# A change to a kernel

A Trainium2 kernel in Tile. Each change is traced through the code before it is run; then its result is given, and at the end why.

## The inputs

From the reference program:

~~~python
D_MODEL = 1024
BATCH = 1
SEQ = 512
DEPTH = 1
GDN_HEADS = 8
GDN_HEAD_DIM = 128
GDN_WIDTH = GDN_HEADS * GDN_HEAD_DIM
GDN_CHUNK = 64
CONV_K = 5
DIL_GROUPS = ((128, 1), (512, 4), (2048, 16))
DIL_N_GROUPS = 3
DIL_HEADS_PER_GROUP = 4
DIL_HEADS = DIL_N_GROUPS * DIL_HEADS_PER_GROUP
DIL_HEAD_DIM = 128
DIL_WIDTH = DIL_HEADS * DIL_HEAD_DIM
DIL_OUT_WIDTH = DIL_HEADS_PER_GROUP * DIL_HEAD_DIM
DIL_BLOCK = 64
REL_BUCKETS = 32
REL_MAX_DIST = 1024
D_FF = 4 * D_MODEL
EPS = 1e-6
NEG = -1e30
C_QA = 0
C_KA = C_QA + GDN_WIDTH
C_VA = C_KA + GDN_WIDTH
C_ZA = C_VA + GDN_WIDTH
C_AF = C_ZA + GDN_WIDTH
C_AB = C_AF + GDN_HEADS
C_BF = C_AB + GDN_HEADS
C_BB = C_BF + GDN_HEADS
C_QB = C_BB + GDN_HEADS
C_KB = C_QB + DIL_WIDTH
C_VB = C_KB + DIL_WIDTH
C_GA = C_VB + DIL_WIDTH
C_GB = C_GA + D_MODEL
IN_COLS = C_GB + D_MODEL
DEPTH_2 = 2
GRID_W = 64
ROPE_THETA = 10000.0
HEAD_DIM = 64
BLOCK = 128
WINDOW = 128
A_HEADS = 6
A_KV_HEADS = 2
B_HEADS = 6
B_KV_HEADS = 2
C_HEADS = 4
def setup_inputs(seed=0):
    out = dict(first_inputs(seed))
    for name, value in second_inputs(seed + 1).items():
        if name != "x":
            out[name + "_2"] = value
    return out
def setup_inputs(seed=0):
    import zlib
    import numpy as np
    out = dict(_drawn_inputs(seed))
    spreads = {}
    factors = {'norm_g_2': 8.0,
     'a_q_norm_2': 8.0,
     'a_k_norm_2': 8.0,
     'b_sink_2': 8.0,
     'c_q_norm_2': 8.0,
     'c_kv_norm_2': 8.0,
     'final_g_2': 2.668}
    for name, (base, spread) in spreads.items():
        noise = np.random.default_rng([zlib.crc32(name.encode()), seed]).standard_normal(out[name].shape)
        drawn = base * np.exp(spread * noise) if base else spread * noise
        out[name] = __import__('jax').numpy.asarray(drawn.astype(out[name].dtype))
    for name, factor in factors.items():
        out[name] = (out[name] * factor).astype(out[name].dtype)
    return out
~~~

## The kernel

This version passes the check below. Parts that the changes do not touch are left out, as marked.

~~~python
import math
from collections import deque
from contextlib import ExitStack
import numpy as np
import concourse.bass as bass
import concourse.tile as tile
from concourse import mybir
F32 = mybir.dt.float32
F32R = mybir.dt.float32r
F16 = mybir.dt.float16
BF16 = mybir.dt.bfloat16
U16 = mybir.dt.uint16
# ... lines 13 to 17 left out
P = 128
S = 512
D = 1024
NT = 4
KD = 8
GH = 8
NEG = -1e30
EPS = 1e-6
MM_NS, TR_NS = 213, 107
SLOT_NS = 24 * MM_NS
# ... lines 28 to 34 stand in the diff
C_AF = 4096
C_QB = C_AF + 32
C_KB = C_QB + 1536
C_VB = C_KB + 1536
C_GA = C_VB + 1536
C_GB = C_GA + 1024
OUT_KS = (((6, 2), (0, 3)), (3, 1), (4, 2))
# ... lines 42 to 44 left out
NZ = sum(k == "z" for p in FILL for k, _ in p)
ROUNDS = (31,) + (20,) * 7 + (12,)
def stream_plan():
# ... lines 48 to 54 left out
    for kind, i in sum(FILL, []):
# ... lines 56 to 82 left out
    for l in range(2):
# ... lines 84 to 89 left out
        for n in range(4):
            for r0, k in OUT_KS[0]:
                plan.append((f"w_out_2.{l}", r0 * P, k, [(n * 256, 256)]))
        plan.append((f"w_out_2.{l}", OUT_KS[1][0] * P, 1, [(0, D)]))
        for n in range(2):
            plan.append((f"w_out_2.{l}", OUT_KS[2][0] * P, OUT_KS[2][1], [(n * 512, 512)]))
# ... lines 96 to 115 left out
def onehot_lines():
    oh = np.zeros((33, 896), np.float32)
    def put(c0, offs, valid, dist):
        for i, (v, r) in enumerate(zip(valid, dist)):
            if v:
                oh[t5_bucket(np.array([r]))[0], c0 + i] = 1.0
            else:
                oh[32, c0 + i] = 1.0
    o0 = np.arange(384) - 191
    put(0, o0, np.abs(o0) <= 64, o0)
    o1 = np.arange(256) - 127
    put(384, o1, np.abs(o1) <= 64, 4 * o1)
    put(640, o1, o1 % 4 == 0, 4 * o1)
# ... lines 129 to 219 left out
class Net:
    def __init__(self, tc, A):
        self.tc, self.nc, self.A = tc, tc.nc, A
# ... lines 223 to 253 left out
    def split_raw(self, raw, f, k, into=None):
        nc = self.nc
        hi, lo = into or self.parts(self.wp, ("whi", "wlo"), self.WB[1])
# ... lines 257 to 262 left out
    def mm3(self, ps, lh, ll, rh, rl, first, last):
        mm = self.nc.tensor.matmul
        mm(ps, lh, rh, start=first, stop=False)
        mm(ps, lh, rl, start=False, stop=False)
        return mm(ps, ll, rh, start=False, stop=last)
    def proj_a(self, act, k=KD):
        hi, lo = self.slot()
        ps = self.pm.tile([P, S], F32, tag="mm", name="mm", bufs=self.MB)
        ah, al = act
        n = hi.shape[-1]
        for i in range(k):
            self.mm3(ps[:n], hi[:, i], lo[:, i], ah[:, i], al[:, i], i == 0, i == k - 1)
        return ps
    def proj_ah(self, act, banks):
        ah, al = act
        sl = [self.slot() for _ in banks]
        for b in range(2):
            c = slice(256 * b, 256 * b + 256)
            for (hi, lo), ps in zip(sl, banks):
                n = hi.shape[-1]
                for i in range(KD):
                    self.mm3(ps[:n, c], hi[:, i], lo[:, i], ah[:, i, c], al[:, i, c], i == 0, i == KD - 1)
# ... lines 285 to 287 left out
    def proj_t(self, act, take):
        ah, al = act
        sl = [self.slot(self.parts(self.yp, ("whi", "wlo"), 1) if i == 3 else None) for i in range(4)]
        wide = [self.tp.tile([P, KD, S], F32R, tag=f"ff{x}", name=f"w{x}", bufs=1).rearrange("p k n -> p (k n)")
                for x in "hl"]
        sl += [self.slot([w[:, i * D:(i + 1) * D] for w in wide]) for i in range(4)]
        def products(t):
            for t, n in ([(0, 0), (1, 0), (0, 1)], [(1, 1)], [(2, 0), (2, 1)], [(3, 0), (3, 1)])[t]:
                c = slice(t * P, (t + 1) * P)
                ps = self.mmbank()
                for q in range(KD):
                    hi, lo = sl[4 * n + q // 2]
                    yield from self.mm3_g(ps, ah[:, q, c], al[:, q, c], hi[:, q % 2], lo[:, q % 2], q == 0, q == KD - 1)
                take(n, t, ps)
        return products
    def proj_b(self, act, n, kk=2, k=KD, tok=None):
        ah, al = act
        pss = [self.pm.tile([P, S], F32, tag="mm", name="mm", bufs=self.MB) for _ in range(NT)]
        for s in range(k // kk):
            hi, lo = self.slot()
            for t in range(NT):
                for i in range(kk):
                    q = s * kk + i
                    self.mm3(pss[t][:, :n], ah[:, q, t * P:(t + 1) * P], al[:, q, t * P:(t + 1) * P],
                             hi[:, i], lo[:, i], q == 0, q == k - 1)
        return pss
    def proj_b2(self, act, sub=None, blocks=((0, 4), (4, 4))):
# ... lines 315 to 317 left out
        for q0, n in blocks:
            hi, lo = self.slot()
            sl += [(q0 + i, hi[:, i], lo[:, i]) for i in range(n)]
        out = []
        for b in range(2):
            ps = self.pm.tile([P, 2, 256], F32, tag="mm", name="mm", bufs=self.MB)
            for j in range(2):
                t = 2 * b + j
                for i, (q, hi, lo) in enumerate(sl):
                    self.mm3(ps[:, j], sub(ah, q, t), sub(al, q, t), hi, lo, i == 0, i == len(sl) - 1)
            out.append(ps)
        return out
    def rsqrt(self, out, in_, scale, eps=EPS):
# ... lines 331 to 333 left out
        nc.vector.tensor_scalar(t[:, :n], in_, scale, eps, ALU.mult, ALU.add)
        nc.gpsimd.tensor_tensor(out, t[:, :n], self.mhalf[:, :n], ALU.pow)
    def split_evict(self, hi, lo, ps, scale):
        nc = self.nc
        nc.scalar.activation(hi, ps, AF.Copy, scale=scale)
        nc.vector.scalar_tensor_tensor(lo, ps, scale, hi.bitcast(F32), ALU.mult, ALU.subtract)
# ... lines 340 to 342 left out
    def row_rstd(self, x, junk):
        nc, sm = self.nc, self.sm
        ss = sm.tile([P, 2], F32, tag="ssq", name="ssq", bufs=8)
        for i in range(2):
            nc.scalar.activation(junk[i], x[:, i * 512:(i + 1) * 512], AF.Square, accum_out=ss[:, i:i + 1])
        r = sm.tile([P, 1], F32, tag="rstd", name="rstd", bufs=8)
        nc.vector.tensor_tensor(r, ss[:, 0:1], ss[:, 1:2], ALU.add)
        self.rsqrt(r, r, 1.0 / D)
        return r
    def norm_T(self, xs, act, gain, pairs=(0, 1)):
        for p in pairs:
            for _ in self.turn_pair([self.normed(xs[t]) for t in (2 * p, 2 * p + 1)], act, gain, p):
                pass
    def normed(self, x):
        xn = self.big("xn")
        r = self.row_rstd(x, (xn[:, 0:512], xn[:, 512:1024]))
        self.nc.vector.tensor_scalar(xn, x, r, None, ALU.mult)
        return xn
    def turn_pair(self, xn, act, gain, p):
        c = slice(256 * p, 256 * p + 256)
        for k in range(0, KD, 2):
            ps = self.trbank()
            for i in range(2):
                for j in range(2):
                    self.transpose(ps[:, i, j * P:(j + 1) * P], xn[j][:, (k + i) * P:(k + i + 1) * P])
# ... lines 368 to 374 stand in the diff
                pass
            done(t)
            xn.append(self.normed(xs[t]))
# ... lines 378 to 385 stand in the diff
        for _ in self.turn_pair(xn[2:], act, gain, 1):
            pass
    def consts(self):
        nc, A, cp = self.nc, self.A, self.cp
        self.mhalf = cp.tile([P, 16], F32, name="mhalf")
        nc.vector.memset(self.mhalf, -0.5)
# ... lines 392 to 394 left out
        nc.sync.dma_start(cf[:, :P], A["cf"][:, :P])
# ... lines 396 to 398 left out
        nc.sync.dma_start(self.colv, A["colv"])
# ... lines 400 to 402 left out
        nc.sync.dma_start(cf[:, P:], A["cf"][:, P:])
        self.rowv = cp.tile([P, 300], F32, name="rowv")
        nc.sync.dma_start(self.rowv, A["rowv"].to_broadcast([P, 300]))
    def gdn_consts(self):
# ... lines 407 to 409 left out
        nc.sync.dma_start(self.sel, self.A["sel"].rearrange("p (t n) -> p t n", t=8))
        self.cu = gp.tile([P, 10, P], U16, name="cu")
        nc.sync.dma_start(self.cu, self.A["cu"].rearrange("p (l n) -> p l n", l=10))
# ... lines 413 to 428 left out
    def gdn_gates(self):
        nc, sm, gp = self.nc, self.sm, self.gp
        ps = self.gates
# ... lines 432 to 442 left out
        nc.vector.tensor_tensor(xg, pt[:, :, 0:16], bc(self.rowv[:, 0:16]), ALU.add)
        tb = st("tb")
        nc.scalar.activation(tb, pt[:, :, 16:32], AF.Tanh, scale=0.5)
        nc.vector.scalar_tensor_tensor(ab, xg, -1.0, xg, ALU.mult, ALU.max)
        nc.scalar.activation(e, ab, AF.Exp, scale=-1.0)
        nc.vector.tensor_scalar(d, e, 2.0, None, ALU.add)
# ... lines 449 to 452 left out
        for k in (13, 11, 9, 7, 5, 3):
            nc.vector.scalar_tensor_tensor(p, p, 1.0 / k, u, ALU.add, ALU.mult)
        nc.vector.scalar_tensor_tensor(p, p, 1.0, e, ALU.add, ALU.mult)
        nc.vector.tensor_scalar(rl, xg, 0.0, None, ALU.max)
        nc.vector.scalar_tensor_tensor(p, p, 2.0, rl, ALU.mult, ALU.add)
# ... lines 458 to 462 left out
        g, self.beta, self.nbeta = lay("g_dec"), lay("beta"), lay("nbeta")
        for dr in range(2):
            nc.vector.tensor_copy(g[:, dr], p[:, :, dr * GH:(dr + 1) * GH])
            nc.vector.tensor_scalar(self.beta[:, dr], tb[:, :, dr * GH:(dr + 1) * GH], 0.5, 0.5, ALU.mult, ALU.add)
        nc.vector.tensor_scalar(self.nbeta, self.beta, -1.0, None, ALU.mult)
        gh, gl = lay("g_hi", F32R), lay("g_lo", F32R)
# ... lines 469 to 475 stand in the diff
        g2 = g.rearrange("p d t h -> p d (t h)")
        for dr in range(2):
            nc.tensor.matmul(pc[:, 0, dr], self.inclT[dr], g2[:, dr], start=True, stop=True)
            nc.tensor.matmul(pc[:, 1, dr], cf["ls" if dr == 0 else "us"], g2[:, dr], start=True, stop=True)
            nc.tensor.matmul(pc[:, 2, dr], self.ones, g2[:, dr], start=True, stop=True)
# ... lines 481 to 487 left out
    def conv_silu(self, ps, ti, out):
# ... lines 489 to 493 left out
        nc.scalar.activation(acc, ps, AF.Copy, scale=w[:, 2:3])
        for k in (0, 1, 3, 4):
            a, b = max(0, 2 - k), S - max(0, k - 2)
            nc.vector.scalar_tensor_tensor(acc[:, a:b], cp[:, a + k - 2:b + k - 2], w[:, k:k + 1], acc[:, a:b],
                                           ALU.mult, ALU.add)
        nc.scalar.activation(cp, acc, AF.Tanh, scale=0.5)
        nc.vector.scalar_tensor_tensor(out, cp, 1.0, acc, ALU.add, ALU.mult)
    def apsum(self, tag, name, shape=(P, S)):
        return (self.pt if tag == "pt" else self.pa).tile(list(shape), F32, tag=tag, name=name, bufs=self.AB[tag])
    def ipsum(self, name, dt=F32):
        return self.pi.tile([P, NT, P], dt, tag="i", name=name, bufs=2)
    def spsum(self, name, shape=(P, NT, P)):
        return self.ps.tile(list(shape), F32, tag="s", name=name, bufs=2)
    def fpsum(self, name, shape=(P, NT, P), dt=F32):
        return self.pf.tile(list(shape), dt, tag="f", name=name, bufs=2)
    def mm3_g(self, ps, lh, ll, rh, rl, first, last):
        mm = self.nc.tensor.matmul
        t = MM_NS * rh.shape[-1] // S
        mm(ps, lh, rh, start=first, stop=False)
        yield t
        mm(ps, lh, rl, start=False, stop=False)
        yield t
        mm(ps, ll, rh, start=False, stop=last)
        yield t
# ... lines 518 to 522 left out
    def proj_a_g(self, act):
        hi, lo = self.slot()
        self.ahead()
        ps = self.mmbank()
        ah, al = act
        for i in range(KD):
            yield from self.mm3_g(ps, hi[:, i], lo[:, i], ah[:, i], al[:, i], i == 0, i == KD - 1)
        return ps
    def proj_b2_g(self, act, out, sub=None, blocks=((0, 4), (4, 4))):
# ... lines 532 to 534 left out
        for q0, n in blocks:
            hi, lo = self.slot()
            sl += [(q0 + i, hi[:, i], lo[:, i]) for i in range(n)]
        self.ahead()
        self.ahead(False)
        for b in range(2):
            ps = self.pm.tile([P, 2, 256], F32, tag="mm", name="mm", bufs=self.MB)
            for j in range(2):
                t = 2 * b + j
                for i, (q, hi, lo) in enumerate(sl):
                    yield from self.mm3_g(ps[:, j], sub(ah, q, t), sub(al, q, t), hi, lo, i == 0, i == len(sl) - 1)
# ... lines 546 to 550 left out
    def after(self, gen, lag=None):
# ... lines 552 to 556 left out
    def fill_one(self):
        t = 0
        while self.main and not t and self.scans >= self.main[0][0]:
            c = next(self.main[0][1], None)
# ... lines 561 to 578 left out
    def pump(self, ns):
        done = 0
# ... lines 581 to 586 left out
    def drive(self, pace, *chains):
        live = list(chains)
        while live:
            done = 0
            for g in list(live):
                while True:
                    with self.tc.high_priority():
                        r = next(g, None)
                    if r is None:
                        live.remove(g)
                    if r != 0:
                        break
                    done += self.fill_one()
            done += self.pump(pace() - done)
            self.filled += done
    def gdn_proj(self, h):
        nc, tp = self.nc, self.tp
# ... lines 604 to 606 left out
        def done():
            st["left"] -= 1
        def squares(ps, i):
            jk = tp.tile([P, P], F32, tag="jk", name="jk", bufs=1)
# ... lines 611 to 650 left out
        nc, tp = self.nc, self.tp
# ... lines 652 to 673 left out
        nc, tp = self.nc, self.tp
# ... lines 675 to 680 left out
    def gdn_inverse(self, nts, ntls):
        nc, tp = self.nc, self.tp
        D2 = range(2)
        h16 = lambda n, b=4: tp.tile([P, NT, P], F16, tag=n, name=n, bufs=b)
        xs, ys = [h16("x") for _ in D2], [h16("y", 3) for _ in D2]
# ... lines 686 to 785 left out
        nc, tp, sm = self.nc, self.tp, self.sm
# ... lines 787 to 861 left out
        self.main, self.small, self.count, self.scans, self.sts = deque(), deque(), 0, 0, {}
# ... lines 863 to 892 left out
        ps = yield from self.proj_a_g(self.hT)
# ... lines 894 to 896 left out
    def dil_consts(self, dram):
        nc, tp = self.nc, self.tp
        scr = tp.tile([P, 5, S], F32, tag="qkd", name="dscr", bufs=1).rearrange("p a n -> p (a n)")
        relb, oh = scr[0:33, 0:12], scr[0:33, 12:908]
# ... lines 901 to 918 left out
        nc, tp = self.nc, self.tp
# ... lines 920 to 927 left out
    def dil_head(self, hh, part, d):
        nc, tp = self.nc, self.tp
        if part == "a":
            assert len(self.skew) == 4
            k0 = d["k0"] = tp.tile([P, S + P], F32, tag="k0", name="k0", bufs=1)
            nc.gpsimd.memset(k0[:, 0:64], 0.0)
            nc.gpsimd.memset(k0[:, S + 64:S + P], 0.0)
            d["qk"] = tp.tile([P, 5, S], F32, tag="qkd", name="qkd", bufs=1)
        k0, qk = d["k0"], d["qk"]
# ... lines 937 to 960 left out
        nc, tp, sm, cf = self.nc, self.tp, self.sm, self.cf
# ... lines 962 to 995 left out
    def dil_weights(self, hh, ex, stats, v0, v12):
        nc, tp, sm, cf = self.nc, self.tp, self.sm, self.cf
# ... lines 998 to 1012 left out
        for z in range(2):
# ... lines 1014 to 1017 left out
            nc.vector.tensor_tensor(ea, st[:, 0], mx, ALU.subtract)
            nc.vector.tensor_tensor(eb, o[:, 0], mx, ALU.subtract)
# ... lines 1020 to 1023 left out
            nc.vector.tensor_tensor(mx, mx, eb, ALU.add)
# ... lines 1025 to 1029 left out
        for z in (1, 0):
            v = v0 if z == 0 else v12
            pt = tp.tile([P, NT, 2, P], F32, tag="ptd", name="ptd", bufs=1)
            for b in range(2):
                ps = self.fpsum("ptp", (P, 2, 2, P))
                yield from self.transposes_g([(ps[:, j, kb], ex[z][:, 2 * b + j, kb * P:(kb + 1) * P])
# ... lines 1036 to 1048 left out
            else:
                nc.vector.tensor_tensor(o12, po.rearrange("p t n -> p (t n)"), o12, ALU.add)
                nc.sync.dma_start(self.obT[hh], o12)
    def rms_add(self, y, x, post, junk):
        nc = self.nc
        r = self.row_rstd(y, (junk[:, 0:512], junk[:, 512:1024]))
        for i, eng in enumerate((nc.gpsimd, nc.vector)):
            c = slice(i * 512, (i + 1) * 512)
            nc.vector.scalar_tensor_tensor(y[:, c], y[:, c], r, post[:, c], ALU.mult, ALU.mult)
            eng.tensor_tensor(x[:, c], x[:, c], y[:, c], ALU.add)
    def big(self, name):
        return self.np.tile([P, D], F32, tag="p4", name=name, bufs=self.NB)
    def merge(self, mg):
        nc, tp = self.nc, self.tp
        acts = []
        for n, src in ((GH, self.oaT), (4, self.obT)):
            hi, lo = (tp.tile([P, n, S], F32R, name=f"o{n}_{x}") for x in "hl")
            for i in range(n):
# ... lines 1067 to 1074 left out
                nc.vector.tensor_tensor(lo[:, i], r, hi[:, i].bitcast(F32), ALU.subtract)
            acts.append((hi, lo))
        for d in range(KD):
            ts_ = []
            for _ in range(2):
                ps = self.proj_a(self.hT)
                g = tp.tile([P, S], F32, tag="gate", name="gate", bufs=6)
                nc.scalar.activation(g, ps, AF.Tanh, scale=0.5)
                ts_.append(g)
            for i, k in enumerate((GH, 4)):
                ps = self.proj_a(acts[i], k)
                nc.vector.scalar_tensor_tensor(ts_[i], ts_[i], 1.0, ps, ALU.add, ALU.mult)
            nc.gpsimd.tensor_tensor(ts_[0], ts_[0], ts_[1], ALU.add)
            nc.scalar.activation(mg[0][:, d], ts_[0], AF.Copy, scale=0.5)
            nc.vector.scalar_tensor_tensor(mg[1][:, d], ts_[0], 0.5, mg[0][:, d].bitcast(F32), ALU.mult, ALU.subtract)
    def post_row(self, i, pool, tag="post", bufs=1):
        t = pool.tile([P, D], F32, tag=tag, name="post", bufs=bufs)
        self.nc.sync.dma_start(t, self.A["post"][i:i + 1].to_broadcast([P, D]))
        return t
    def rows4(self, name, pool):
        return [pool.tile([P, D], F32, tag="y", name=name, bufs=NT) for _ in range(NT)]
    def norm_tiles(self, name):
        return tuple(self.np.tile([P, KD, S], F32R, tag="h16", name=f"{name}_{x}", bufs=2) for x in "hl")
# ... lines 1098 to 1104 stand in the diff
        ah, al = (pool.tile([P, KD, S], F32R, tag=f"ff{x}", name=f"ff{x}", bufs=1) for x in "hl")
        pss = self.proj_ah(h2, [self.mmbank() for _ in range(3)]) if g == 0 else []
        for j in range(8):
            ps = pss[j] if j < len(pss) else self.proj_a(h2)
            r = self.tp.tile([P, S], F32, tag="t2", name="relu", bufs=self.TB)
            nc.scalar.activation(r, ps, AF.Relu)
            nc.gpsimd.tensor_tensor(r, r, r, ALU.mult)
            nc.scalar.copy(ah[:, j], r)
            nc.vector.tensor_tensor(al[:, j], r, ah[:, j].bitcast(F32), ALU.subtract)
        def take(n, t, ps):
# ... lines 1115 to 1117 left out
            else:
                nc.vector.tensor_tensor(o, ps, o, ALU.add)
# ... lines 1120 to 1124 left out
    def layer_consts(self):
        nc, tp = self.nc, self.tp
# ... lines 1127 to 1129 left out
        nc.sync.dma_start(self.rope, self.A["rope"].rearrange("p (t n) -> p t n", t=NT))
        wm = tp.tile([P, S], F32, tag="e", name="wm", bufs=3)[:, 0:3 * P]
        nc.sync.dma_start(wm, self.A["wmask"])
# ... lines 1133 to 1160 left out
    def silu2(self, out, ps, shape=None):
        nc = self.nc
        nc.scalar.activation(out, ps, AF.Tanh, scale=0.5)
        nc.vector.scalar_tensor_tensor(out, out, 1.0, ps, ALU.add, ALU.mult)
    def store_v(self, vt, t, ps, scale=1.0):
        nc = self.nc
        nc.scalar.activation(vt[:, t, :, 0:64], ps, AF.Copy, scale=scale)
        nc.vector.scalar_tensor_tensor(vt[:, t, :, 64:128], ps, scale, vt[:, t, :, 0:64].bitcast(F32),
                                       ALU.mult, ALU.subtract)
    def qpair(self, src, scale):
        nc = self.nc
        ps = self.apsum("pt", "qp")
# ... lines 1173 to 1175 left out
        for b in range(2):
            q = self.tp.tile([P, S], F32R, tag="qk", name="q_op", bufs=self.QB)
            a, c = slice(64 * b, 64 * b + 64), slice(64 - 64 * b, 128 - 64 * b)
            nc.scalar.activation(q[a], ps[a], AF.Copy, scale=scale)
            nc.vector.scalar_tensor_tensor(q[c], ps[a], scale, q[a].bitcast(F32), ALU.mult, ALU.subtract)
            out.append(q)
        return out
    def ksplit(self, src, rows=P):
        nc = self.nc
        ps = self.apsum("pt", "kp")
        for t in range(NT):
            self.transpose(ps[:rows, t * P:(t + 1) * P], src(t))
        hi, lo = (self.tp.tile([P, S], F32R, tag="qk", name="k_op", bufs=self.QB) for _ in range(2))
        nc.scalar.copy(hi[:rows], ps[:rows])
        nc.vector.tensor_tensor(lo[:rows], ps[:rows], hi[:rows].bitcast(F32), ALU.subtract)
        return hi, lo
    def attend(self, scores, blocks, v, sink=None):
        nc, tp, sm = self.nc, self.tp, self.sm
        den = sm.tile([P, NT], F32, tag="den", name="den", bufs=4)
        po, parts = [], {}
        def exps(t):
            k0, k1 = blocks[t]
            w = (k1 - k0) * P
# ... lines 1199 to 1210 left out
        def turn(t):
            b, j = divmod(t, 2)
            kb0, kb1 = rng(b)
            if j == 0:
                parts["p"] = [self.np.tile([P, NT, 256], F32R, tag="p4", name="pT", bufs=self.NB) for _ in range(2)]
            ph, pl = parts["p"]
            e = parts.pop(t)
            k0, k1 = blocks[t]
            n, o0 = k1 - k0, k0 - kb0
# ... lines 1220 to 1222 left out
            oh, ol = (a[:, o0:o0 + n, j * P:(j + 1) * P] for a in (ph, pl))
            nc.scalar.copy(oh, pt[:, :n])
            nc.vector.tensor_tensor(ol, pt[:, :n], oh.bitcast(F32), ALU.subtract)
            for i in list(range(0, o0)) + list(range(o0 + n, kb1 - kb0)):
# ... lines 1227 to 1243 left out
    def heads(self, jobs, also):
# ... lines 1245 to 1260 left out
        for s in range(n + 2):
# ... lines 1262 to 1279 left out
            self.scans += 1
            yield 1
    def head_out(self, o, b, po, den, gate):
        nc = self.nc
        a, c = slice(64 * b, 64 * b + 64), slice(64 - 64 * b, 128 - 64 * b)
        nc.scalar.copy(o[a], po[c])
        nc.vector.tensor_tensor(o[a], po[a], o[a], ALU.add)
# ... lines 1287 to 1295 left out
        return self.tp.tile([P, S], F32, tag="o32", name="o32", bufs=5)
    def latents(self, l, h):
        nc, tp, sm = self.nc, self.tp, self.sm
        gq = self.colv[:, 33 + 3 * l:36 + 3 * l]
        cT = []
        krT = tp.tile([P, S], F32, tag="e", name="krT", bufs=3)
        banks = [self.mmbank(), self.mmbank(), self.apsum("ps", "mm3")]
        for i, (w, ps) in enumerate(zip((P, 64, P), self.proj_ah(h, banks))):
            hi, lo = (tp.tile([P, S], F32R, tag="qk", name="c_op", bufs=self.QB) for _ in range(2))
            self.split_evict(hi[:w], lo[:w], ps[:w], gq[:w, i:i + 1])
            sq = tp.tile([P, S], F32, tag="e", name="csq", bufs=3)
            nc.scalar.activation(sq[:w], ps[:w], AF.Square)
            if i == 1:
# ... lines 1309 to 1315 stand in the diff
        wc = self.A["wc"][:, 1280 * l:1280 * (l + 1)]
        def qk_proj(st, rope_c, rope_s, norm):
            qt = st["qt"] = tp.tile([P, NT, 640], F32, tag="qt", name="qt", bufs=2)
            sq = None
            if norm:
                sq = st["sq"] = sm.tile([P, 2, NT, 4], F32, tag="sq", name="sq", bufs=2)
            def out(hf, b, ps):
                tb = slice(2 * b, 2 * b + 2)
                z, u = (tp.tile([P, 2, 4, 64], F32, tag=n, name=n, bufs=b) for n, b in (("zt", 2), ("zu", 1)))
                p4 = ps.rearrange("p t (h n) -> p t h n", h=4)
                if norm:
                    v = lambda a: a[:, hf, tb].rearrange("p t h -> p (t h)")
                    nc.scalar.activation(u, p4, AF.Square)
                    nc.vector.tensor_reduce(sq[:, hf, tb], u, axis=AX.X, op=ALU.add)
# ... lines 1330 to 1333 left out
                for h0, n, kind in groups:
                    hs = slice(h0, h0 + n)
# ... lines 1336 to 1346 left out
                nc.gpsimd.tensor_tensor(qd, z[:, :, 0:m], u[:, :, 0:m], ALU.add)
# ... lines 1348 to 1352 left out
                for j in range(2):
                    kd = qt[:, 2 * b + j, 384:640].rearrange("p (h d n) -> p h d n", h=2, d=2)
                    kz, ku = (a[:, j, 2:4, None, :].to_broadcast([P, 2, 2, 64]) for a in (z, u))
                    nc.gpsimd.tensor_tensor(kd, kz, ku, ALU.add)
# ... lines 1357 to 1359 left out
            for hf in range(2):
                yield from self.proj_b2_g(h, lambda b, ps: out(hf, b, ps))
        def v_proj(st):
# ... lines 1363 to 1368 left out
            yield from self.proj_b2_g(h, out)
        def g_proj(st):
            yield from self.proj_b2_g(h, lambda b, ps: self.silu2(st["g"][:, 2 * b:2 * b + 2, 128:384], ps))
        gc = tp.tile([P, NT, 384], F32, tag="gt", name="gc", bufs=2)
        def c_gate():
            yield from self.proj_b2_g(h, lambda b, ps: self.silu2(gc[:, 2 * b:2 * b + 2, 0:256], ps))
        def w_out(n):
            def out(b, ps):
                x = xr[:, 2 * b:2 * b + 2, n * 256:(n + 1) * 256]
                nc.vector.tensor_tensor(x, ps, x, ALU.add)
            yield from self.proj_b2_g((oh, ol), out, blocks=OUT_KS[0])
        def w_out_row(k):
            hi, lo = self.slot()
            for t in range(NT):
                c = slice(t * P, (t + 1) * P)
                for n in range(2):
                    m = slice(n * 512, (n + 1) * 512)
                    ps = self.mmbank()
                    yield from self.mm3_g(ps, oh[:, k, c], ol[:, k, c], hi[:, 0, m], lo[:, 0, m], True, True)
                    x = xr[:, t, m]
                    nc.vector.tensor_tensor(x, ps, x, ALU.add)
# ... lines 1390 to 1397 stand in the diff
                (1, v_proj(sa)), (1, g_proj(sa)), (C_END, qk_proj(sb, (bco, bco), (bsi, bsi), False)),
                (C_END, v_proj(sb)), (C_END, g_proj(sb))] + [(A_END, w_out(n)) for n in range(4)] + [(O3_AT, w_out_row(3))]
        self.main, self.small, self.count, self.scans = deque(main), deque(), 0, 0
        wq, wk = (self.split_weights(w, k, self.parts4())
                  for w, k in ((wc[:, 0:768], 2), (wc[:, 768:1280], 1)))
        yield 1
# ... lines 1404 to 1406 left out
        for t in range(NT):
            nc.tensor.transpose(pk[:, t], krT[64:96, t * P:(t + 1) * P], self.ident[64:96, 64:96])
        krt = sm.tile([P, NT, 32], F32, tag="krt", name="krt", bufs=1)
        nc.scalar.copy(krt, pk)
        for t in range(NT):
            c = slice(t * P, (t + 1) * P)
            for i in range(3):
                sq, w = cT[i][3], cT[i][2]
                nc.tensor.matmul(cs[:, t, i // 2:i // 2 + 1], sq[:w, c], self.ones1[:w], start=i != 1, stop=i > 0)
                for _ in range(3):
# ... lines 1417 to 1423 left out
        vc = [tp.tile([P, NT, 2, 128], F32R, tag="v", name="vc", bufs=3) for _ in range(2)]
        mcos, msin = rc[:, :, 256:288], rc[:, :, 288:320]
        for t in range(NT):
# ... lines 1427 to 1429 left out
            nc.vector.tensor_tensor(kc[:, t, :, 64:96], tt[:, 0:1].to_broadcast([P, 4, 32]),
                                    uu[:, 0:1].to_broadcast([P, 4, 32]), ALU.add)
        while self.main[0][0] == 0:
            yield 1
        for t in range(NT):
            ps = self.apsum("ps", "uq")
            for i in range(2):
                hi, lo, w, _ = cT[i]
                c = slice(t * P, (t + 1) * P)
                self.mm3(ps[:, :384], hi[:w, c], lo[:w, c], wq[0][:w, i], wq[1][:w, i], i == 0, i == 1)
            q4 = qc[:, t]
            nc.scalar.activation(q4, ps[:, :384].rearrange("p (h n) -> p h n", h=4), AF.Copy, scale=rs[:, t, 0:1])
            tt, uu = (sm.tile([P, 4, 32], F32, tag=n, name=n, bufs=2) for n in ("rt", "ru"))
            self.rope_apply(q4[:, :, 64:96], 4, 32, mcos[:, t], msin[:, t], tt, uu)
            nc.vector.tensor_tensor(q4[:, :, 64:96], tt, uu, ALU.add)
        for t in range(NT):
            ps = self.apsum("pt" if t < 2 else "ps", "ukv")
            hi, lo = cT[2][:2]
            c = slice(t * P, (t + 1) * P)
            self.mm3(ps, hi[:, c], lo[:, c], wk[0][:, 0], wk[1][:, 0], True, True)
            p4 = ps.rearrange("p (h n) -> p h n", h=4)
            nc.scalar.activation(kc[:, t, :, 0:64], p4[:, :, 0:64], AF.Copy, scale=rs[:, t, 1:2])
            for i in range(2):
                self.store_v(vc[i], t, p4[:, 2 * i:2 * i + 2, 64:128], rs[:, t, 1:2])
        self.scans = 1
# ... lines 1455 to 1462 left out
        def c_job(hd):
            pi, b = divmod(hd, 2)
            g = lambda: gc[:, :, pi * P:(pi + 1) * P]
            qk = []
            def ops(a):
                if b == 0 and a is qc:
                    o[6 + pi] = self.o_pair()
                qk.append(self.ksplit(lambda t: a[:, t, hd], 96))
            def head():
                (qh, ql), (kh, kl) = qk
                def scores(ps, t, k0, k1):
                    c = slice(t * P, (t + 1) * P)
                    self.mm3(ps, qh[:96, c], ql[:96, c], kh[:96, k0:k1], kl[:96, k0:k1], True, True)
                return self.attend(scores, full, lambda kb: vc[pi][:, kb, b])
            end = lambda po, den: self.head_out(o[6 + pi], b, po, den, g()[:, :, 64 * b:64 * b + 64])
            return {0: lambda: ops(qc), 3: lambda: ops(kc)}, head, end, pair_end(6 + pi, g) if b else None
        def gqa_jobs(o0, st, blocks, sinks=False, mask=None):
# ... lines 1480 to 1482 left out
            def job(hd):
                pi, b = divmod(hd, 2)
                g = lambda: st["g"][:, :, pi * P:(pi + 1) * P]
                def ops():
                    qs[pi] = self.qpair(lambda t: st["qt"][:, t, P * pi:P * (pi + 1)], 0.125)
                    o[o0 + pi] = self.o_pair()
                def head():
                    q, (kh, kl) = qs[pi][b], kk[hd // 3]
                    def scores(ps, t, k0, k1):
                        c = slice(t * P, (t + 1) * P)
                        if mask is not None:
                            m0 = P + k0 - t * P
                            nc.tensor.matmul(ps, self.ident_r, mask[:, m0:m0 + k1 - k0], start=True, stop=False)
                        nc.tensor.matmul(ps, q[:, c], kh[:, k0:k1], start=mask is None, stop=False)
                        nc.tensor.matmul(ps, q[:, c], kl[:, k0:k1], start=False, stop=True)
                    return self.attend(scores, blocks, lambda kb: st["v"][:, kb, hd // 3],
                                       sk[:, hd:hd + 1] if sinks else None)
                end = lambda po, den: self.head_out(o[o0 + pi], b, po, den, g()[:, :, 64 * b:64 * b + 64])
                pre = {1: ops} if b == 0 else {}
                if hd in (0, 3):
                    pre[3] = lambda: keys(hd // 3)
                return pre, head, end, pair_end(o0 + pi, g) if b else None
            return [job(hd) for hd in range(6)]
# ... lines 1506 to 1527 stand in the diff
        psum = lambda n, b: tc.tile_pool(name=n, bufs=b, space=PSUM, reuse_waits="tile")
        with (
            ExitStack() as outer,
            pool("cp") as self.cp, pool("wp") as self.wp, pool("sm") as self.sm,
            tc.tile_pool(name="dram", bufs=1, space=DRAM) as dram,
        ):
# ... lines 1534 to 1536 left out
            xrow = lambda t: self.A["x"][t * P:(t + 1) * P]
# ... lines 1538 to 1543 left out
            ):
                self.NB, self.MB = 4, 2
                self.trbank = lambda: self.fpsum("tr", (P, 2, 256))
                with pool("bp") as self.np:
                    xs = [self.np.tile([P, D], F32, name=f"x{t}") for t in range(NT)]
                    for t in range(2):
                        nc.sync.dma_start(xs[t], xrow(t))
                    consts = self.consts()
                    next(consts)
                    for t in range(2, NT):
                        nc.sync.dma_start(xs[t], xrow(t))
                    next(consts, None)
                    self.norm_T(xs, self.hT, self.colv[:, 0:8], (0,))
                    for _ in range(2):
                        self.split_ahead()
                    self.norm_T(xs, self.hT, self.colv[:, 0:8], (1,))
# ... lines 1560 to 1569 left out
            mg = tuple(mgp.tile([P, KD, S], F32R, tag=f"ff{x}", name=f"mg_{x}") for x in "hl")
            xr = xrp.tile([P, NT, D], F32, name="xr")
            xs = [xr[:, t] for t in range(NT)]
# ... lines 1573 to 1580 left out
            for t in range(NT):
                nc.sync.dma_start(xs[t], xrow(t))
            post = self.post_row(0, yp)
            ys = self.rows4("y", yp)
            def take(n, t, ps):
                nc.scalar.copy(ys[t][:, n * 512:(n + 1) * 512], ps)
            h2 = self.add_norm(ys, xs, post, yp, self.colv[:, 8:16], self.proj_t(mg, take), lambda: None)
            post = self.post_row(1, yp)
            f = self.rows4("f", yp)
            for g in range(4):
                last = self.ff_group(h2, g, (self.tp, mgp)[g % 2], f)
            def opens():
# ... lines 1593 to 1595 left out
                self.pm, self.pa, self.pt = (lay.enter_context(psum(n, b)) for n, b in (("pm3", 2), ("pa", 4), ("pt", 2)))
                self.trbank = lambda: self.apsum("pt", "tr", (P, 2, 256))
            gains = [self.colv[:, 16 + 8 * l:24 + 8 * l] for l in range(2)]
            h = self.add_norm(f, xs, post, yp, gains[0], last, opens)
            right.close()
            self.QB = 8
# ... lines 1602 to 1624 stand in the diff
def kernel(**inputs):
    import concourse.bacc as bacc
    from concourse.bass_utils import run_bass_kernel_spmd
    nc = bacc.Bacc("TRN2", target_bir_lowering=False, num_devices=1)
    arrays = prep(inputs)
    A = {n: nc.dram_tensor(n, a.shape, mybir.dt.from_np(a.dtype), kind="ExternalInput").ap()
         for n, a in arrays.items()}
    A["out"] = nc.dram_tensor("out", (S, D), F32, kind="ExternalOutput").ap()
    with tile.TileContext(nc) as tc:
        build(tc, A)
    r = run_bass_kernel_spmd(nc, [arrays], core_ids=[0])
    return r.results[0]["out"][None]
~~~

## The check

Each version is built for the chip and then run in the instruction-level simulator with its race detector on. The run must end, and the outputs must be finite and agree with the reference within bounds. A version can fail by a data race, a semaphore race, a deadlock, NaN or inf, wrong values, a read of memory that it has not written, or a refusal by the build. The simulator fills memory that was never written with NaN and refuses most reads of bytes that still belong to an earlier tile. Tile gives a tile its slot at its first write; tiles of one tag take their slots in the order in which the code first writes them, while other ready work may be reordered; a deadlock over slots is found when the kernel is built. The race detector takes semaphore waits and drains, with what follows from them, as order. Queue order serves between TensorE's matmuls and transposes, except in the row-tile case below; on another engine it does not order a compute instruction's write after an earlier compute instruction's read, whatever the distance. It also counts as data races, when nothing orders them, two engines on one PSUM bank and 32-partition quadrant, reads included; two matmuls from different row tiles of one tiling mode into one bank and quadrant; and two Pool instructions in which different Q7 cores both read or both write the same 16 partitions, the cores being counted from each operand's start partition. A wait on an engine's compute instruction covers its earlier compute instructions. Most reads of SBUF or PSUM bytes last written under another tensor's name are refused, padding included.

## Change 1, to the kernel above

~~~diff
--- before.py
+++ after.py
@@ -28,7 +28,7 @@
 HALF, QF = 512, 0.9
 LAG, DIL_LAG = 45, 110
 C_END, A_END, O3_AT = 19, 47, 54
-BESIDE = (2, 10)
+BESIDE, BESIDE_2 = (2, 10), (3, 3)
 SPLIT_AT = 41
 LAYER_PACE = ((1, 1500), (18, 1800), (42, 1700), (47, 3000), (99, 1200))
 C_QA, C_KA, C_VA, C_ZA = 0, 1024, 2048, 3072
@@ -368,7 +368,7 @@
             for i in range(2):
                 self.split_evict(act[0][:, k + i, c], act[1][:, k + i, c], ps[:, i], gain[:, k + i:k + i + 1])
             yield
-    def norm_last(self, xs, act, gain, products, done, opens):
+    def norm_last(self, xs, act, gain, products, beside, done=lambda t: None, opens=lambda: None):
         xn = []
         for t in range(3):
             for _ in products(t):
@@ -378,8 +378,10 @@
         first = self.turn_pair(xn[:2], act, gain, 0)
         with self.tc.manual_schedule(engines={self.nc.tensor.engine}):
             for i, _ in enumerate(products(3)):
-                if i >= BESIDE[0] and (i - BESIDE[0]) % BESIDE[1] == 0:
+                if i >= beside[0] and (i - beside[0]) % beside[1] == 0:
                     next(first, None)
+            for _ in first:
+                pass
         done(3)
         opens()
         xn.append(self.normed(xs[3]))
@@ -469,7 +471,7 @@
         nc.vector.tensor_copy(gh, g)
         nc.vector.tensor_tensor(gl, g, gh.bitcast(F32), ALU.subtract)
         self.gsplit = (gh, gl)
-        for _ in range(4):
+        for _ in range(5):
             yield 1
         pc = self.spsum("pc_g", (P, 3, 2, NT * GH))
         cf = self.cf
@@ -1098,7 +1100,7 @@
     def add_norm(self, ys, xs, post, pool, gain, products, opens):
         junk = [pool.tile([P, D], BF16, tag="junk", name="junk", bufs=1) for _ in range(4)]
         h = self.norm_tiles("hn")
-        self.norm_last(xs, h, gain, products, lambda t: self.rms_add(ys[t], xs[t], post, junk[t]), opens)
+        self.norm_last(xs, h, gain, products, BESIDE, lambda t: self.rms_add(ys[t], xs[t], post, junk[t]), opens)
         return h
     def ff_group(self, h2, g, pool, f):
         nc = self.nc
@@ -1309,7 +1311,7 @@
                 nc.scalar.copy(krT[64:96], ps[64:96])
             cT.append((hi, lo, w, sq))
         return cT, krT
-    def layer(self, l, xr, h, oo, cT, krT):
+    def layer(self, l, xr, h, oo, last, cT, krT):
         nc, tp, sm = self.nc, self.tp, self.sm
         tabs = self.rope_tables(l)
         rc = self.rope
@@ -1390,8 +1392,12 @@
         oh, ol = oo
         o = [None] * KD
         def split_o(i):
-            nc.scalar.activation(oh[:, i], o[i], AF.Copy, scale=0.5)
-            nc.vector.scalar_tensor_tensor(ol[:, i], o[i], 0.5, oh[:, i].bitcast(F32), ALU.mult, ALU.subtract)
+            if i in last:
+                hi, lo = last[i] = [tp.tile([P, S], F32R, tag="qk", name="o_op", bufs=self.QB) for _ in range(2)]
+            else:
+                hi, lo = oh[:, i], ol[:, i]
+            nc.scalar.activation(hi, o[i], AF.Copy, scale=0.5)
+            nc.vector.scalar_tensor_tensor(lo, o[i], 0.5, hi.bitcast(F32), ALU.mult, ALU.subtract)
         bco, bsi = rc[:, :, 128:192], rc[:, :, 192:256]
         sa, sb = {}, {}
         main = [(0, c_gate()), (1, qk_proj(sa, (tabs[0][0], tabs[1][0]), (tabs[0][1], tabs[1][1]), True)),
@@ -1506,22 +1512,44 @@
         sk = self.nsink
         jobs = [c_job(hd) for hd in range(4)] + gqa_jobs(0, sa, full) + gqa_jobs(3, sb, near, True, self.wmask)
         yield from self.heads(jobs, {SPLIT_AT + i: lambda k=k: split_o(k) for i, k in enumerate((6, 7, 0, 1, 2))})
-    def layer_end(self, xr, oh, ol):
-        nc = self.nc
+    def layer_end(self, xr, last):
         sl = [self.slot() for _ in range(2)]
-        k0, kn = OUT_KS[2]
-        for t0 in (0, 2):
-            pss = {}
-            for i in range(kn):
-                for t in (t0, t0 + 1):
+        ks = list(last)
+        pss = {}
+        def products(t):
+            for k, ts in ((0, (0, 1)), (1, (0,))) if t == 0 else ((1, (1,)),) if t == 1 else ((0, (t,)), (1, (t,))):
+                oh, ol = last[ks[k]]
+                for t in ts:
                     c = slice(t * P, (t + 1) * P)
                     for n, (hi, lo) in enumerate(sl):
-                        if i == 0:
+                        if k == 0:
                             pss[t, n] = self.mmbank() if t % 2 == 0 else self.apsum("ps", "mm4")
-                        self.mm3(pss[t, n], oh[:, k0 + i, c], ol[:, k0 + i, c], hi[:, i], lo[:, i], i == 0, i == kn - 1)
-                        if i == kn - 1:
+                        ps = pss[t, n]
+                        yield from self.mm3_g(ps, oh[:, c], ol[:, c], hi[:, k], lo[:, k], k == 0, k == 1)
+                        if k == 1:
                             x = xr[:, t, n * 512:(n + 1) * 512]
-                            nc.vector.tensor_tensor(x, pss[t, n], x, ALU.add)
+                            self.nc.vector.tensor_tensor(x, ps, x, ALU.add)
+        return products
+    def out_tile(self, t, x, post):
+        nc = self.nc
+        half = lambda a: [a[:, i * 512:(i + 1) * 512] for i in range(2)]
+        out = self.A["out"][t * P:(t + 1) * P]
+        jk = [self.tp.tile([P, S], F32, tag="e", name="junk", bufs=3) for _ in range(2)]
+        if t < NT - 1:
+            r = self.row_rstd(x, jk)
+            for x_, p_ in zip(half(x), half(post)):
+                nc.vector.scalar_tensor_tensor(x_, x_, r, p_, ALU.mult, ALU.mult)
+            nc.sync.dma_start(out, x)
+            return
+        xp = self.big("xn")
+        for eng, y, x_, p_ in zip((nc.gpsimd, nc.vector), half(xp), half(x), half(post)):
+            eng.tensor_tensor(y, x_, p_, ALU.mult)
+        r = self.row_rstd(x, jk)
+        (y0, y1), (o0, o1) = half(xp), half(out)
+        nc.vector.tensor_scalar(y1, y1, r, None, ALU.mult)
+        nc.sync.dma_start(o1, y1)
+        nc.scalar.activation(y0, y0, AF.Copy, scale=r)
+        nc.sync.dma_start(o0, y0)
     def run(self):
         tc, nc = self.tc, self.nc
         pool = lambda n: tc.tile_pool(name=n, bufs=1, reuse_waits="tile")
@@ -1602,23 +1630,22 @@
             self.tp = lay.enter_context(pool("tp4"))
             self.layer_consts()
             for l in range(2):
-                if l:
-                    h = self.norm_tiles("hl")
-                    self.norm_T(xs, h, gains[l])
                 oo = self.norm_tiles("ol")
                 lat = self.latents(l, h)
+                last = dict.fromkeys(range(OUT_KS[2][0], sum(OUT_KS[2])))
                 with tc.manual_schedule(engines={nc.tensor.engine}):
-                    self.drive(lambda: next(q for end, q in LAYER_PACE if self.scans < end), self.layer(l, xr, h, oo, *lat))
+                    self.drive(lambda: next(q for end, q in LAYER_PACE if self.scans < end),
+                               self.layer(l, xr, h, oo, last, *lat))
                     self.pump(math.inf)
-                self.layer_end(xr, *oo)
+                products = self.layer_end(xr, last)
+                if l == 0:
+                    h = self.norm_tiles("hl")
+                    self.norm_last(xs, h, gains[1], products, BESIDE_2)
             post = self.post_row(2, self.np, "p4", self.NB)
             for t in range(NT):
-                jk = [self.tp.tile([P, S], F32, tag="e", name="junk", bufs=3) for _ in range(2)]
-                r = self.row_rstd(xs[t], jk)
-                for i in range(2):
-                    c = slice(i * 512, (i + 1) * 512)
-                    nc.vector.scalar_tensor_tensor(xs[t][:, c], xs[t][:, c], r, post[:, c], ALU.mult, ALU.mult)
-                nc.sync.dma_start(self.A["out"][t * P:(t + 1) * P], xs[t])
+                for _ in products(t):
+                    pass
+                self.out_tile(t, xs[t], post)
             lay.close()
 def build(tc, A):
     Net(tc, A).run()
~~~

### Trace

1. The hunks in order.
- `BESIDE_2 = (3, 3)` is a new constant.
- `norm_last` takes `beside`, gives `done` and `opens` defaults, and drains `first` inside the manual block.
- `gdn_gates` yields 5 times instead of 4 before `pc` (tag `s`).
- `add_norm` passes `BESIDE` explicitly.
- `layer` gains `last`. `split_o` writes keys in `last` to new tiles of tag `qk`, the others to `oh`/`ol` (tag `h16`).
- `layer_end` becomes a generator factory over tags `mm` and `ps`, with two weight slots.
- `out_tile` is new: tags `e`, `p4`, `ssq`, `rstd`, `rs`, and the out DMAs.
- `run` replaces layer 1's `norm_T` with `norm_last` over layer 0's products, and the final loop uses the products.

2. `norm_last` in `add_norm`. Its `products(3)` covers (3,0) and (3,1), 8 × 3 yields each, so 48. `BESIDE` fires at i = 2, 12, 22, 32, 42. `turn_pair` yields at k = 0, 2, 4, 6, and the fifth `next` ends it. The added drain adds nothing here. The positional call `BESIDE, lambda ..., opens` matches the signature.

3. `norm_last` after layer 0. `products(3)` gives ks 0 and 1, n 0 and 1, three matmuls each: 12 yields. `(3, 3)` fires at 3, 6, 9, so three turns, and the drain issues the fourth before `xn.append(self.normed(xs[3]))`. All eight k columns of tokens 0..255 are written, and the last `turn_pair` covers 256..511. No column of `hl` is left unwritten.

4. Which contraction rows go where? `OUT_KS[2]` is `(4, 2)`, so `range(4, 6)` gives keys 4 and 5. `w_out` reads 6, 7, 0, 1, 2; `w_out_row(3)` reads row 3. Neither touches `oh[:, 4]` or `oh[:, 5]`, which are now unwritten. The sole reader of 4 and 5 is `layer_end`, through `last[ks[k]]`. The dict keeps order 4, 5, matching `hi[:, 0]`, `hi[:, 1]` of slots with first row 4 and k = 2. The calls for 3, 4 and 5 must come from left-out lines near `pair_end`; the printed `heads` call splits only 6, 7, 0, 1, 2.

5. Can `qk` with `QB = 8` run out? The jobs are c 0..3, sa 4..9, sb 10..15. Key 4 is o[3+1], finished after sb head 3. Then live tiles are keys for heads 3..5 (2), q of pair 2 (2), `last[4]` (2), and possibly the ending q pair 1 (2): 8 at most. Keys of heads 0..2 have had their last reader in head 2. For key 5, no further q or key allocation follows, giving at most keys 2, q 2, `last` 4, again 8. Layer 1's `latents` takes six `c_op` tiles. With four `last` tiles live that would be ten, but every read of `last` stands in `products`, issued before `latents`, and no product waits on a `c_op`. The slots come back.

6. Tag `h16`, two buffers: could `hl` overwrite something being read? `hl` is first written by `split_evict` in `first`, while `products(3)` is still issuing. The old contents are `ol_h` and `ol_l`. Their matmul readers are `w_out` and `w_out_row`, all emitted by the end of `self.pump(math.inf)`, before `layer_end`. In the old form `layer_end` read `oh`, and writing `hl` between its products would have been a cycle on the tensor order: a transpose bank waits for eviction, eviction for the slot, the slot for a later matmul. Moving 4 and 5 into `qk` removes that reader. No cycle.

7. PSUM in `products`. Trip 0: k=0 for t=0 takes two `mm` banks, for t=1 two `ps` banks; k=1 for t=0 closes the first two and adds into `xr`. Trip 1 closes the `ps` pair. Trip 2 takes `mm` again after its adds, trip 3 takes `ps` again. At most 2 + 2 are live, the same pairs the old loop held. Each bank is a full [P, 512] fp32, 2 KiB, with one group: start at k=0, stop at k=1. The Trainium skill's PSUM page says a second `first_mm` in the same bank and quadrant clears an open group's bits; here no two open groups share a bank. Vector reads come after the stop matmul, a tracked dependency. Transposes use tag `pt`, other banks.

8. Tensor order in the manual block. At i = 3 come transposes of `xn[0]`, `xn[1]`. These need `xr` rows 0 and 1, complete after trips 0 and 1, which precede the block. Their evictions need ACT and DVE only. `normed(xs[2])` needs trip 2, also before. `normed(xs[3])` follows the block. Four `p4` tiles are wanted at most; even with fewer, `xn[0]` is free once `first` is drained.

9. Weight slots. `layer_end` calls `self.slot()` twice immediately, at the same place in the stream as before, so plan order holds. They stay live through trip 3, and the next `slot()` is in `latents`, after it. In layer 1 no later slot exists.

10. `out_tile`. For t = 0..2 the arithmetic is the old one. For t = 3, `y = x*post` per half, then times `r`: the same product. `xp` halves are written by `gpsimd.tensor_tensor` and `vector.tensor_tensor`, all SBUF operands, legal for Pool. `y1` is scaled in place by DVE, `y0` by ACT with a `[P, 1]` scale; the ACT operation reads what Pool wrote, a tracked cross-engine dependency. Each half goes out after its scaling. `post` holds one `p4` slot, `xp` a second. `jk` takes two of three `e` slots per tile, freed by the Square activations. The output row slices are disjoint.

11. `x` for each t is final before use: products(1) finishes t=1 before `out_tile(1)`, and `pss[1, n]` survives `out_tile(0)` untouched, whose instructions take no PSUM.

12. `gdn_gates` with five yields. `pc` takes its `s` slot one drive round later. Consumers of its results stand in left-out lines, so whether one would be traced before is not visible. The change shifts emission by one round only, and Tile orders a read through a tracked tile behind the writes traced before it.

13. Space: no new tag or larger shape appears; `qk`, `p4`, `e` keep their sizes.

14. Weighing: the riskiest new access is the write of `hl` amid `products(3)`, closed by `oh, ol = last[ks[k]]`, which takes the late reads off `h16`. The residual doubts are the hidden `pair_end`/`heads` timing on `qk` and the extra gate round. The forecast is a pass.

Verdict before the run: it passes the check (chance of passing: 84 in 100).

### Result

The version passed the check.

## Why change 1 passed

A near version read memory that it had not written, or went out of bounds:

~~~text
RuntimeError: Attempt to read data for sbuf tensor hl_h_15799 (id: 1977) accessed memory that's potentially conflicting with
  - ol_h_12248 (line 1097, 
~~~

From that version to this one:

~~~diff
--- before.py
+++ after.py
@@ -29,5 +29,5 @@
 LAG, DIL_LAG = 45, 110
 C_END, A_END, O3_AT = 19, 47, 54
-BESIDE = (2, 10)
+BESIDE, BESIDE_2 = (2, 10), (3, 3)
 SPLIT_AT = 41
 LAYER_PACE = ((1, 1500), (18, 1800), (42, 1700), (47, 3000), (99, 1200))
@@ -369,5 +369,5 @@
                 self.split_evict(act[0][:, k + i, c], act[1][:, k + i, c], ps[:, i], gain[:, k + i:k + i + 1])
             yield
-    def norm_last(self, xs, act, gain, products, done, opens):
+    def norm_last(self, xs, act, gain, products, beside, done=lambda t: None, opens=lambda: None):
         xn = []
         for t in range(3):
@@ -379,6 +379,8 @@
         with self.tc.manual_schedule(engines={self.nc.tensor.engine}):
             for i, _ in enumerate(products(3)):
-                if i >= BESIDE[0] and (i - BESIDE[0]) % BESIDE[1] == 0:
+                if i >= beside[0] and (i - beside[0]) % beside[1] == 0:
                     next(first, None)
+            for _ in first:
+                pass
         done(3)
         opens()
@@ -1099,5 +1101,5 @@
         junk = [pool.tile([P, D], BF16, tag="junk", name="junk", bufs=1) for _ in range(4)]
         h = self.norm_tiles("hn")
-        self.norm_last(xs, h, gain, products, lambda t: self.rms_add(ys[t], xs[t], post, junk[t]), opens)
+        self.norm_last(xs, h, gain, products, BESIDE, lambda t: self.rms_add(ys[t], xs[t], post, junk[t]), opens)
         return h
     def ff_group(self, h2, g, pool, f):
@@ -1639,5 +1641,5 @@
                 if l == 0:
                     h = self.norm_tiles("hl")
-                    self.norm_last(xs, h, gains[1], products, lambda t: None, lambda: None)
+                    self.norm_last(xs, h, gains[1], products, BESIDE_2)
             post = self.post_row(2, self.np, "p4", self.NB)
             for t in range(NT):
~~~

The easiest place to break is the call `self.norm_last(xs, h, gains[1], products, BESIDE_2)`. `turn_pair` is a generator of four turns, k = 0, 2, 4, 6, each writing two k planes of tokens 0..255. It advances only when something calls `next`.

`layer_end`'s `products(3)` yields 2 k × 2 n × 3 matmuls = 12 times. With `(3, 3)` the calls fall at i = 3, 6, 9, which gives three turns. The added `for _ in first: pass` issues the fourth, so all eight planes of `hl` are written before `latents` reads them.

The near version counted with `BESIDE = (2, 10)` and had no drain. Within i = 0..11 only i = 2 fires, so only planes 0 and 1 were written for tokens 0..255. Planes 2..7 of that half kept the bytes of earlier `h16` tiles. That matches the message: a read of `hl_h` meets bytes of `ol_h`. The message does not name the reading instruction; it is likely a matmul of `latents`.

In `add_norm` the same constant was enough: 48 yields fire at 2, 12, 22, 32, 42, five calls for four turns. The deciding count comes from the code; the refusal of another tile's bytes is the checker's rule, shown by the message.

On a chip. No chip run of this version is shown, and a pass in the simulator leaves that open.

The trace in hindsight. Step 3 decided it. It counted 12 yields, three calls and the drained fourth turn, and concluded that no column of `hl` stays unwritten. Step 2 gave the matching count, 48 yields and five calls, for `add_norm`.

Step 14 ranked the release of `h16` as the riskiest access, while the near run failed at the count closed in step 3. The cycle described in step 6 for the old `oh` reader is not run.

Steps 4, 5 and 12 rested on left-out lines: who splits keys 3, 4 and 5, when `qk` tiles are released, and who reads the gate results. The pass settles that slots suffice, which the build decides, and for the simulator that the fifth gate yield is harmless.

To carry over. When a generator whose turns write a tile is advanced from inside another loop, and that loop is given a new producer, recount the producer's yields against the turns and check that a drain follows before the tile is read.
